# A change to a kernel

A Trainium2 kernel in raw Bass. Each change is traced through the code before it is run; then its result is given, and at the end why.

## The inputs

From the reference program:

~~~python
D_MODEL = 1024
BATCH = 1
SEQ = 512
DEPTH = 2
HEAD_DIM = 64
N_HEADS = D_MODEL // HEAD_DIM
ATTN_DIM = N_HEADS * HEAD_DIM
D_FF = 256 * ((8 * D_MODEL // 3 + 255) // 256)
ROPE_THETA = 10000.0
RMS_EPS = 1e-6
N_A_LAYERS = DEPTH // 2
N_B_LAYERS = DEPTH - N_A_LAYERS
MOBA_BLOCK = 256
MOBA_TOPK = 3
MOBA_Q_CHUNK = 16
DILATED_BRANCHES = ((128, 1), (512, 4), (2048, 16))
N_BRANCHES = len(DILATED_BRANCHES)
N_SUBLAYERS = 3
kernel_name = "yoco_moba_longnet_macaron_adaln"
_drawn_inputs = setup_inputs
def setup_inputs(seed: int = 0) -> dict:
    key = jax.random.key(seed)
    ks = jax.random.split(key, 17)
    D, F = D_MODEL, D_FF
    def w(k, shape, fan_in, gain=1.0):
        return jax.random.normal(k, shape, jnp.float32) * (gain * fan_in ** -0.5)
    def norm_gain(k, shape):
        return 1.0 + 0.05 * jax.random.normal(k, shape, jnp.float32)
    return {
        "x": jax.random.normal(ks[0], (BATCH, SEQ, D), jnp.float32),
        "c": jax.random.normal(ks[1], (BATCH, D), jnp.float32),
        "ada_w": w(ks[2], (DEPTH, D, N_SUBLAYERS * 3 * D), D, 0.5),
        "ada_b": 0.02 * jax.random.normal(ks[3], (DEPTH, N_SUBLAYERS * 3 * D), jnp.float32),
        "norm_g": norm_gain(ks[4], (DEPTH, N_SUBLAYERS, D)),
        "ffn_w_gate": w(ks[5], (DEPTH, 2, D, F), D),
        "ffn_w_up": w(ks[6], (DEPTH, 2, D, F), D),
        "ffn_w_down": w(ks[7], (DEPTH, 2, F, D), F),
        "moba_w_qkv": w(ks[8], (N_A_LAYERS, D, 3 * ATTN_DIM), D),
        "moba_w_o": w(ks[9], (N_A_LAYERS, ATTN_DIM, D), ATTN_DIM),
        "kv_ada_w": w(ks[10], (D, 2 * D), D, 0.5),
        "kv_ada_b": 0.02 * jax.random.normal(ks[11], (2 * D,), jnp.float32),
        "kv_norm_g": norm_gain(ks[12], (D,)),
        "kv_w": w(ks[13], (D, N_BRANCHES * 2 * ATTN_DIM), D),
        "dil_w_q": w(ks[14], (N_B_LAYERS, D, N_BRANCHES * ATTN_DIM), D),
        "dil_w_o": w(ks[15], (N_B_LAYERS, ATTN_DIM, D), ATTN_DIM),
        "final_g": norm_gain(ks[16], (D,)),
    }
def setup_inputs(seed=0):
    import zlib
    import numpy as np
    out = dict(_drawn_inputs(seed))
    spreads = {}
    factors = {'ada_b': 2.789, 'norm_g': 3.48, 'kv_ada_b': 8.0, 'kv_norm_g': 8.0}
    for name, (base, spread) in spreads.items():
        noise = np.random.default_rng([zlib.crc32(name.encode()), seed]).standard_normal(out[name].shape)
        drawn = base * np.exp(spread * noise) if base else spread * noise
        out[name] = __import__('jax').numpy.asarray(drawn.astype(out[name].dtype))
    for name, factor in factors.items():
        out[name] = (out[name] * factor).astype(out[name].dtype)
    return out
~~~

## The kernel

This version passes the check below. Parts that the changes do not touch are left out, as marked.

~~~python
from contextlib import ExitStack
import numpy as np
import concourse.bass as bass
from concourse import mybir
F32 = mybir.dt.float32
F32R = mybir.dt.float32r
BF16 = mybir.dt.bfloat16
ALU = mybir.AluOpType
ACT = mybir.ActivationFunctionType
P = 128
D = 1024
S = 512
F = 2816
HEADS = 16
HD = 64
EPS = 1e-6
KT = D // P
FT = F // P
TT = S // P
G = HEADS // 4
HALF = HD // 2
NB = 3
UNIT = 1024
PAIR = 256
DOWN_KS = (4, 4, 4, 4, 4, 2)
FULL_KS = (4, 4)
# ... lines 27 to 32 left out
UNIT0, PAIR0 = {}, {}
_u = _p = 0
for _name, _n in PHASES:
    UNIT0[_name], PAIR0[_name] = _u, _p
# ... lines 37 to 44 left out
ADA_SLOTS = 4
SUB_BLOCK = (0, 3, 6, 11, 14, 17)
KV_BLOCK = 9
ADA_BLOCKS = 20
# ... lines 49 to 59 left out
OUT_K = 6
OUT_N = OUT_K * P
OUT_SUBSTEPS = {step: (2 * step - 4, 2 * step - 3) for step in range(2, 12)} | {step: (step + 8,) for step in range(12, 16)}
OUT_HIGH = {3: 2, 4: 3, 6: 4, 7: 5, 9: 6, 10: 7, 13: 8}
OUT_LOW = {4: 2, 5: 3, 7: 4, 8: 5, 10: 6, 11: 7, 14: 8}
OUT_ADD = {3: 0, 5: 1, 6: 2, 8: 3, 9: 4, 11: 5, 12: 6}
# ... lines 66 to 72 stand in the diff
        def sem(name):
            return ctx.enter_context(nc.semaphore(name))
        def sb(stack, name, shape, dt=F32):
            return stack.enter_context(nc.sbuf_tensor(name, shape, dt))
        x = sb(ctx, "x", [P, KT, S])
        h_hi = sb(ctx, "h_hi", [P, KT, S], F32R)
        h_lo = sb(ctx, "h_lo", [P, KT, S], F32R)
        w_raw = sb(ctx, "w_raw", [P, 2, UNIT])
        w_hi = sb(ctx, "w_hi", [P, 2, UNIT], F32R)
        w_lo = sb(ctx, "w_lo", [P, 2, UNIT], F32R)
        tmp = sb(ctx, "tmp", [P, 5, S])
# ... lines 84 to 86 left out
        mod = sb(ctx, "mod", [P, ADA_BLOCKS, KT])
        mod_bias = sb(ctx, "mod_bias", [P, ADA_BLOCKS, KT])
        gain = sb(ctx, "gain", [P, 8, KT])
# ... lines 90 to 92 left out
        a_col = sb(ctx, "a_col", [P, KT])
# ... lines 94 to 97 left out
        idle = sb(ctx, "idle", [P, S], BF16)
        with ExitStack() as ffn_space:
            act_hi = sb(ffn_space, "act_hi", [P, FT, S], F32R)
            act_lo = sb(ffn_space, "act_lo", [P, FT, S], F32R)
            silu_g = sb(ffn_space, "silu_g", [P, 2, S])
# ... lines 103 to 108 stand in the diff
            rotated = sb(mixer_space, "rotated", [P, 2, S])
            rot_st = sb(mixer_space, "rot_st", [P, 2, 2, S], F32R)
            v_out = sb(mixer_space, "v_out", [P, 4, TT, 2, HD], F32R)
            q_st = sb(mixer_space, "q_st", [P, 2, NB, S], F32R)
            k_hi = sb(mixer_space, "k_hi", [P, 2, NB, S], F32R)
# ... lines 114 to 126 left out
        ps = ctx.enter_context(nc.psum_tensor("ps", [P, 8, 512], F32))
        flat = ps[:].rearrange("p b n -> p (b n)")
        rb = ps[:, 4, :]
        stat = ps[:, 5, 0:TT]
        ada_ps = flat[:, 6 * 512:6 * 512 + ADA_W]
        scores = flat[:, 4 * 512:4 * 512 + 6 * P]
# ... lines 133 to 138 stand in the diff
        dram_k = {"A": scratch("ka", (G, 1, 2, 2, P, S)), "B": scratch("kb", (G, NB, 2, 2, P, S))}
        dram_v = {"A": scratch("va", (G, 1, 4, P, TT * 2 * HD)), "B": scratch("vb", (G, NB, 4, P, TT * 2 * HD))}
        w_landed = [sem("w_landed0"), sem("w_landed1")]
        w_hi_done = sem("w_hi_done")
        w_lo_done = [sem("w_lo_done0"), sem("w_lo_done1")]
        unit_used = sem("unit_used")
        pair_free = sem("pair_free")
        consts_in, x_in, tables_in = sem("consts_in"), sem("x_in"), sem("tables_in")
        c_ready, setup = sem("c_ready"), sem("setup")
        ada_landed = [sem(f"ada_landed{n}") for n in range(ADA_SLOTS)]
        ada_added = sem("ada_added")
        ada_summed = sem("ada_summed")
        lanes_summed = sem("lanes_summed")
        mod_ready = sem("mod_ready")
        col_ready = sem("col_ready")
        silu_done, act_hi_done, act_lo_done = sem("silu_done"), sem("act_hi_done"), sem("act_lo_done")
        x_first = sem("x_first")
        part_added, tile_done = sem("part_added"), sem("tile_done")
        sq_done, sum_done = sem("sq_done"), sem("sum_done")
        stat_done, rms_done, rinv_done = sem("stat_done"), sem("rms_done"), sem("rinv_done")
        diag_done, rb_done = sem("diag_done"), sem("rb_done")
        xar_done, h_hi_done, h_lo_done = sem("xar_done"), sem("h_hi_done"), sem("h_lo_done")
        rope_done = sem("rope_done")
        q_stored, k_stored, v_stored = sem("q_stored"), sem("k_stored"), sem("v_stored")
# ... lines 163 to 168 stand in the diff
        o_sum_done = sem("o_sum_done")
        ot_done = sem("ot_done")
        att_done = sem("att_done")
        y_done, out_stored = sem("y_done"), sem("out_stored")
        carrier = sem("carrier")
        def classes(ap):
            return ap.rearrange("p (c l) -> p c l", c=4)
        def by_class(ap):
            return ap.rearrange("p (l c) -> p c l", c=4)
        def h_count(name):
            order = ("ffn0", "mixA", "woA", "ffn1", "kv", "ffn2", "mixB", "woB", "ffn3")
            return KT * order.index(name)
        def rope_before(name):
            return {"mixA": 0, "kv": 16, "mixB": 40}[name]
        def w_dma(sp, u, slot, src, first=False):
            if not first:
                sp.wait_ge(w_lo_done[slot], u - slot)
            n = src.shape[1]
            sp.dma_start(w_raw[:, slot, 0:n], src).then_inc(w_landed[slot], 16)
        def w_split_hi(act, u, slot, n=UNIT, first=False):
            act.wait_ge(w_landed[slot], u * 8 - slot * 8 + 16)
            if not first:
                act.wait_ge(unit_used, u - 1)
            nc.scalar.copy(w_hi[:, slot, 0:n], w_raw[:, slot, 0:n]).then_inc(w_hi_done, 1)
        def w_split_lo(eng, u, slot, n=UNIT):
            eng.wait_ge(w_hi_done, u + 1)
            eng.tensor_tensor(w_lo[:, slot, 0:n], w_raw[:, slot, 0:n],
                              w_hi[:, slot, 0:n].bitcast(F32), ALU.subtract).then_inc(w_lo_done[slot], 2)
        def three_passes(out_ap, l_hi, l_lo, r_hi, r_lo, start, stop, skip=False):
            nc.tensor.matmul(out_ap, l_hi, r_hi, start=start, stop=False, skip_group_check=skip)
            nc.tensor.matmul(out_ap, l_hi, r_lo, start=False, stop=False, skip_group_check=skip)
            return nc.tensor.matmul(out_ap, l_lo, r_hi, start=False, stop=stop, skip_group_check=skip)
        def pe_k_tile(bank, slot, k4, in_hi, in_lo, k, last_k):
            for j in range(2):
                cols = slice(k4 * PAIR + j * P, k4 * PAIR + (j + 1) * P)
# ... lines 204 to 215 stand in the diff
        def pe_keep_busy(n, bank=0):
            for _ in range(n):
                nc.tensor.matmul(ps[:, bank, :], idle[:, 0:P], idle[:], start=True, stop=True)
        def pe_stats(pe, r, name=None):
            bank = {"ffn1": 7, "ffn3": 3}.get(name, 0)
            if name is not None:
                if bank == 0:
                    pe.wait_ge(pair_free, PAIR0["ffn3"] + FT + 5 if name == "final" else PAIR0[name] + 1)
                pe_keep_busy(WARM_SUM[name], bank)
            pe.wait_ge(sum_done, 9 * (r + 1))
            for t in range(TT):
                mm = nc.tensor.matmul(stat[:, t:t + 1], tmp[:, 2, t * P:(t + 1) * P], ones[:, 0:1],
                                      start=True, stop=True)
            mm.then_inc(stat_done, 1)
# ... lines 230 to 236 left out
        def pe_ada_sum(pe, block):
            pe.wait_ge(ada_added, block * KT + KT)
            pe.wait_ge(mod_ready, block)
            for n in range(KT):
                cols = slice(n * P, (n + 1) * P)
                mm = nc.tensor.transpose(ada_ps[:, cols], ada_acc[:, cols], ident[:])
            mm.then_inc(ada_summed, 1)
        def pe_pair(pe, u0, pair, bank, ks, in_hi, in_lo, k_ready=None, between=None):
            last_k, k = sum(ks) - 1, 0
            for j, kn in enumerate(ks):
                pe.wait_ge(w_lo_done[j % 2], u0 + j - j % 2 + 2)
                if j == 0:
                    pe.wait_ge(pair_free, pair + 1)
                for k4 in range(kn):
                    if k_ready is not None:
                        k_ready(pe, k)
                    mm = pe_k_tile(bank, j % 2, k4, in_hi, in_lo, k, last_k)
                    k += 1
                mm.then_inc(unit_used, 1)
                if j == 0 and between is not None:
                    between()
# ... lines 258 to 263 left out
            def body(i, block=None):
                for b in range(2):
                    between = (lambda: pe_ada_sum(pe, block)) if block is not None and b == 0 else None
                    pe_pair(pe, i * 4 + u0 + 2 * b, i * 2 + p0 + b, 2 * b, FULL_KS, h_hi, h_lo,
                            h_ready if b == 0 else None, between)
# ... lines 269 to 291 left out
        def pe_out_part(pe, name, n):
# ... lines 293 to 299 left out
            for k in (n % 3 * 2, n % 3 * 2 + 1):
                if tile == 0:
                    pe.wait_ge(h_lo_done, h_count(name) + k + 1)
                cols = slice(k * P, (k + 1) * P)
                mm = three_passes(ps[:, tile % 3, :], w_hi[:, tile % 2, cols], w_lo[:, tile % 2, cols],
# ... lines 305 to 307 left out
        def pe_out_tail(pe, name, tile, k):
            slot, c = tile // 4, (tile % 4 * 2 + k - OUT_K) * P
            if k == OUT_K:
                if tile % 4 == 0:
                    out_unit_ready(pe, name, 8 + slot)
                if tile == 0:
                    pe.wait_ge(h_lo_done, h_count(name) + OUT_K + 1)
# ... lines 315 to 318 left out
            elif tile == 0:
                pe.wait_ge(h_lo_done, h_count(name) + KT)
            mm = three_passes(ps[:, TAIL_BANK[tile % 4], :], w_hi[:, slot, c:c + P], w_lo[:, slot, c:c + P],
                              h_hi[:, k, :], h_lo[:, k, :], k == OUT_K, k == KT - 1)
            if k == KT - 1:
                mm.then_inc(unit_used if tile % 4 == 3 else tile_done, 1)
        def pe_kv(pe):
# ... lines 326 to 339 stand in the diff
            is_a = layer == "A"
            nb = 1 if is_a else NB
            u0, p0, h0 = UNIT0[name], PAIR0[name], h_count(name)
            st0, hd0 = (0, 0) if is_a else (STEPS * G, HEADS)
            def tiles(s):
                return s % 4 + 1 if is_a else 6
            def substep(g, n):
                pair, k = n // KT, n % KT
                unit, bank = n // 4, 2 * (pair % 2)
                if n % 4 == 0:
                    pe.wait_ge(w_lo_done[unit % 2], g * 6 + u0 + unit - unit % 2 + 2)
                if is_a:
                    if k == 0:
                        pe.wait_ge(pair_free, g * 3 + p0 + pair + (2 if pair == 0 else 1))
                    if n < KT:
                        pe.wait_ge(h_lo_done, h0 + k + 1)
                    if pair == 2:
                        mm = pe_k_tile_v(bank, unit % 2, k % 4, k, KT - 1)
                    else:
                        mm = pe_k_tile(bank, unit % 2, k % 4, h_hi, h_lo, k, KT - 1)
                else:
                    if n % 4 == 0:
                        pe.wait_ge(pair_free, g * 3 + p0 + pair + (1 if unit in (0, 2, 4) else 2))
                    for j in range(2):
                        kt = 2 * (n % 4) + j
                        cols = slice(kt * P, (kt + 1) * P)
                        if n < 4:
                            pe.wait_ge(h_lo_done, h0 + kt + 1)
                        mm = three_passes(ps[:, unit % 3, :], w_hi[:, unit % 2, cols],
# ... lines 369 to 491 left out
        def ada_dma(sp, block, k, first=False):
# ... lines 493 to 496 left out
        def ada_add(dve, block, k):
            v, slot = block * KT + k, k % ADA_SLOTS
# ... lines 499 to 509 left out
        def mod_store(dve, block):
# ... lines 511 to 515 left out
            nc.vector.tensor_tensor(mod[:, at, :], mod_sum[:].rearrange("p (o n) -> p o n", o=1),
                                    mod_bias[:, at, :], ALU.add).then_inc(mod_ready, 1)
        NORMS = ("ffn0", "mixA", "ffn1", "kv", "ffn2", "mixB", "ffn3")
        def sum_clear(dve, r):
            dve.wait_ge(stat_done, r)
            nc.vector.memset(tmp[:, 2, :], 0.0).then_inc(sum_done, 1)
        def act_rms(act, r):
            act.wait_ge(stat_done, r + 1)
            nc.scalar.activation(rms[:], stat, ACT.Sqrt, bias=eps[:, 0:1], scale=1.0 / D).then_inc(rms_done, 1)
        def dve_diag(dve, r):
            dve.wait_ge(rms_done, r + 1)
            nc.vector.reciprocal(rinv[:], rms[:]).then_inc(rinv_done, 1)
            dve.wait_ge(rinv_done, r + 1)
            for t in range(TT):
                op = nc.vector.tensor_scalar(diag[:, t, :], ident[:], rinv[:, t:t + 1], None, ALU.mult)
# ... lines 531 to 536 stand in the diff
                                           op1=ALU.mult).then_inc(col_ready, 1)
# ... lines 538 to 550 stand in the diff
                    dve.wait_ge(h_lo_done, h0 + k - 1)
                nc.vector.scalar_tensor_tensor(out=tmp[:, 3 + k % 2, :], in0=x[:, k, :],
                                               scalar=a_col[:, k:k + 1], in1=rb, op0=ALU.mult,
                                               op1=ALU.mult).then_inc(xar_done, 1)
# ... lines 555 to 565 stand in the diff
        def act_residual(act, name, u0, p0, ks, r, res):
            n_u = len(ks)
            def body(i, last):
                for b in range(2):
                    u, p = i * (2 * n_u) + u0 + n_u * b, i * 2 + p0 + b
# ... lines 571 to 573 left out
                    for j in range(2):
# ... lines 575 to 577 left out
                        else:
                            act.wait_ge(pair_free, p + 3)
# ... lines 580 to 585 left out
        def loop_of_two(eng, body, last, unrolled=False):
# ... lines 587 to 592 left out
        def dve_residual(dve, name, u0, p0, ks, r, res, block, factor, col_n, ada_block=None):
# ... lines 594 to 598 left out
            def body(i, last):
# ... lines 600 to 623 left out
        def act_ffn(act, f, r_next):
            name = f"ffn{f}"
            u0, p0 = UNIT0[name], PAIR0[name]
            def body(i, last=False):
                for b in range(2):
                    u, p = i * 4 + u0 + 2 * b, i * 2 + p0 + b
                    act.wait_ge(unit_used, u + 2)
                    act.wait_ge(pair_free, p + 1)
                    nc.scalar.activation(silu_g[:, b, :], ps[:, 2 * b, :], ACT.Silu).then_inc(silu_done, 1)
                    w_split_hi(act, u + 3, 1)
                    act.wait_ge(pair_free, p + 3)
                    t = i * 2 + b
                    t = slice(t, t + 1) if isinstance(t, int) else bass.ds(t, 1)
                    nc.scalar.copy(act_hi[:, t, :], prod[:, b:b + 1, :]).then_inc(act_hi_done, 1)
                    if not (last and b == 1):
                        w_split_hi(act, u + 4, 0)
            w_split_hi(act, u0 + 2, 0)
            with act.Fori(0, FT // 2 - 1) as i:
                body(i)
            body(FT // 2 - 1, last=True)
            act_residual(act, name, u0 + 2 * FT, p0 + FT, DOWN_KS, r_next, (0, 2, 3, 5)[f])
        def dve_ffn(dve, f, r_next, block, col_n):
# ... lines 646 to 659 stand in the diff
                        for k in ADA_BEFORE_PROD[q0 + b]:
                            ada_add(dve, block, k)
                    dve.wait_ge(silu_done, t + FT * f + 1)
                    nc.vector.tensor_tensor(prod[:, b, :], ps[:, 2 * b + 1, :], silu_g[:, b, :],
                                            ALU.mult).then_inc(pair_free, 1)
# ... lines 665 to 667 left out
                    nc.vector.tensor_tensor(act_lo[:, at, :], prod[:, b:b + 1, :],
                                            act_hi[:, at, :].bitcast(F32),
                                            ALU.subtract).then_inc(act_lo_done, 1)
# ... lines 671 to 685 left out
        def sp_ffn(sp, f):
            u0 = UNIT0[f"ffn{f}"]
            block0 = ADA_IN_FFN.get(f)
            def body(i, q0=None, block=None, last=False):
                for b in range(2):
                    for kh in range(2):
                        src = down[f, 0] if last and b == 1 else gate_up[f, i * 2 + b + 1]
                        w_dma(sp, i * 4 + u0 + 2 * b + kh + 2, kh, src[:, kh * UNIT:(kh + 1) * UNIT])
                        if block is not None:
                            k = 2 * (q0 + b) + kh + 2
                            ada_dma(sp, block if k < KT else block + 1, k % KT)
# ... lines 697 to 726 left out
        def rope_multiply(dve, x1, x2, rope_n, halves=(0, 1)):
            if 0 in halves:
                dve.wait_ge(rope_done, rope_n)
            factors = ((x1, cos), (x2, sin), (x2, cos), (x1, sin))
            for half in halves:
                for n in (2 * half, 2 * half + 1):
                    src, table = factors[n]
                    op = nc.vector.tensor_tensor(tmp[:, n, :], ps[:, src, :], table[:], ALU.mult)
            if 1 in halves:
                op.then_inc(pair_free, 1)
        def rope_add(pool, pair, n):
            pool.wait_ge(pair_free, pair + 3)
            pool.wait_ge(rot_lo_done, n)
            nc.gpsimd.tensor_tensor(rotated[:, 0, :], tmp[:, 0, :], tmp[:, 1, :],
                                    ALU.subtract).then_inc(rope_done, 1)
            nc.gpsimd.tensor_tensor(rotated[:, 1, :], tmp[:, 2, :], tmp[:, 3, :],
                                    ALU.add).then_inc(rope_done, 1)
        def rot_high(act, n, busy, busy_n):
            act.wait_ge(rope_done, n * 2 + 2)
            act.wait_ge(busy, busy_n)
            nc.scalar.copy(rot_st[:, 0], rotated[:]).then_inc(rot_hi_done, 1)
        def rot_low(dve, n):
            dve.wait_ge(rot_hi_done, n + 1)
            nc.vector.tensor_tensor(rot_st[:, 1], rotated[:], rot_st[:, 0].bitcast(F32),
                                    ALU.subtract).then_inc(rot_lo_done, 1)
        def rot_store(pool, n, dst, dst_sem):
            pool.wait_ge(rot_lo_done, n + 1)
            pool.sem_inc(carrier, 1)
            pool.dma_start(dst.rearrange("a h p t -> p a h t"), rot_st[:].bitcast(F32)).then_inc(dst_sem, 16)
# ... lines 756 to 759 left out
        def v_high(act, bank, n, used):
            act.wait_ge(unit_used, used)
            act.wait_ge(v_stored, n * 16)
            for half in range(2):
                nc.scalar.copy(v_part(half, 0), v_ps(bank, half)).then_inc(v_hi_done, 1)
        def v_low(dve, bank, n, halves=(0, 1)):
            for half in halves:
                dve.wait_ge(v_hi_done, n * 2 + half + 1)
                op = nc.vector.tensor_tensor(v_part(half, 1), v_ps(bank, half),
                                             v_part(half, 0).bitcast(F32), ALU.subtract)
            if 1 in halves:
                op.then_inc(pair_free, 1)
        def v_store(pool, pair, dst):
            pool.wait_ge(pair_free, pair + 3)
# ... lines 774 to 806 stand in the diff
                w_dma(sp, u0 + j, j, kv_w[j])
# ... lines 808 to 816 stand in the diff
            sp.wait_ge(ada_summed, {"mixA": 8, "kv": 14, "mixB": 20}[name])
            order = 0 if name == "mixA" else 1
            sp.dma_start(cos[:], cos_t[order]).then_inc(tables_in, 16)
# ... lines 820 to 1175 left out
        block = ctx.enter_context(nc.Block())
# ... lines 1177 to 1200 left out
        def _(act):
# ... lines 1202 to 1207 left out
            for n in range(KT):
                if n >= 2:
                    act.wait_ge(sum_done, n)
                nc.scalar.activation(tmp[:, n % 2, :], x[:, n, :], ACT.Square).then_inc(sq_done, 1)
# ... lines 1212 to 1216 left out
            act_norm(act, "mixA", SUB_BLOCK[1])
            act_mixer(act, "mixA")
            act_out_tail(act, "woA", 2)
            act_rms(act, 2)
            act_norm(act, "ffn1", SUB_BLOCK[2])
# ... lines 1222 to 1229 stand in the diff
            act_mixer(act, "mixB")
            act_out_tail(act, "woB", 5)
            act_rms(act, 5)
            act_norm(act, "ffn3", SUB_BLOCK[5])
# ... lines 1234 to 1236 left out
        def _(dve):
# ... lines 1238 to 1240 left out
            nc.vector.memset(a_col[:], 0.0).then_inc(pair_free, 1)
            nc.vector.memset(g_col[:], 0.0).then_inc(pair_free, 1)
# ... lines 1243 to 1251 left out
            col = 1
            dve.wait_ge(pair_free, 2)
# ... lines 1254 to 1258 left out
            dve_mixer(dve, "mixA", SUB_BLOCK[1] + 2, col + 3)
            dve_out_tail(dve, "woA", 2)
            dve_diag(dve, 2)
            dve_norm(dve, "ffn1", 2, SUB_BLOCK[2], 2, col + 4)
            dve_ffn(dve, 1, 3, SUB_BLOCK[2] + 2, col + 5)
# ... lines 1264 to 1271 stand in the diff
            mod_store(dve, ADA_IN_FFN[2] + ADA_LOOPED)
            dve_mixer(dve, "mixB", SUB_BLOCK[4] + 2, col + 10)
            dve_out_tail(dve, "woB", 5)
            dve_diag(dve, 5)
            dve_norm(dve, "ffn3", 5, SUB_BLOCK[5], 5, col + 11)
# ... lines 1277 to 1279 left out
            for k in range(KT):
                nc.vector.scalar_tensor_tensor(out=x[:, k, :], in0=x[:, k, :],
                                               scalar=gain[:, GAIN_FINAL, k:k + 1], in1=rb,
                                               op0=ALU.mult, op1=ALU.mult).then_inc(y_done, 1)
# ... lines 1284 to 1295 left out
        def _(pe):
# ... lines 1297 to 1302 left out
            pe_stats(pe, ROUND["mixA"], "mixA")
            pe_mixer(pe, "mixA")
            pe_stats(pe, ROUND["ffn1"], "ffn1")
# ... lines 1306 to 1313 stand in the diff
            pe_stats(pe, ROUND["ffn3"], "ffn3")
            pe_ffn(pe, 3)
            pe_stats(pe, ROUND["final"], "final")
def class_order():
    return np.arange(S).reshape(S // 4, 4).T.reshape(-1)
# ... lines 1319 to 1335 left out
def pack_pair(w):
    k, n = w.shape
    return w.reshape(k // P, P, n).transpose(1, 0, 2).reshape(P, k // P * n)
def pack_units(pairs):
    packed = np.stack([pack_pair(w) for w in pairs])
    return packed.reshape(len(pairs), P, 2, UNIT).transpose(0, 2, 1, 3).reshape(2 * len(pairs), P, UNIT)
# ... lines 1342 to 1348 left out
def rotary_columns(w):
    return w.reshape(D, 4, 2, HALF).transpose(0, 2, 1, 3).reshape(D, PAIR)
# ... lines 1351 to 1353 left out
def kernel(**inputs):
# ... lines 1355 to 1370 left out
    def group_columns(w, g):
        return w[:, g * PAIR:(g + 1) * PAIR]
    qkv = v["moba_w_qkv"][0].reshape(D, 3, D)
    pairs_a = []
    for g in range(G):
# ... lines 1376 to 1385 stand in the diff
        "x_t": v["x"][0][order].T.reshape(KT, P, S).transpose(1, 0, 2),
        "c_col": columns(v["c"][0]),
        "ada": ada.reshape(KT, P, ADA_BLOCKS, ADA_W).transpose(2, 0, 1, 3),
        "ada_bias": columns(ada_bias),
        "gains": columns(gains),
# ... lines 1391 to 1397 stand in the diff
        "mask_a": m_a.astype(ml_dtypes.bfloat16),
        "mask_b": m_b.astype(ml_dtypes.bfloat16),
        "ident_in": np.eye(P, dtype=np.float32),
# ... lines 1401 to 1411 left out
~~~

## The check

Each version is built for the chip and then run in the instruction-level simulator with its race detector on. The run must end, and the outputs must be finite and agree with the reference within bounds. A version can fail by a data race, a semaphore race, a deadlock, NaN or inf, wrong values, a read of memory that it has not written, or a refusal by the build. The simulator fills memory that was never written with NaN and refuses most reads of bytes that still belong to an earlier tile.

## Change 1, to the kernel above

~~~diff
--- before.py
+++ after.py
@@ -66,7 +66,8 @@
 OUT_IN = {0: (0, 1), 1: (2, 3), 2: (4, 5), 13: (6,)}
 TAIL_BANK = (0, 1, 2, 6)
 WARM_SUM = {"mixA": 10, "ffn1": 17, "kv": 10, "mixB": 10, "ffn3": 17, "final": 13}
-WARM_ROOT, WARM_NORM, WARM_KV = 6, 12, 26
+WARM_ROOT, WARM_NORM = 6, 12
+NEXT_ROWS = ((0, 1), (2, 3), (4, 5), (6, 7))
 def build(nc, x_t, c_col, ada, ada_bias, gains, gate_up, down, mixa_w, kv_w, mixb_w, cos_t, sin_t,
           mask_a, mask_b, ident_in, out):
     with ExitStack() as ctx:
@@ -103,6 +104,12 @@
             prod = sb(ffn_space, "prod", [P, 2, S])
             ada_raw = sb(ffn_space, "ada_raw", [P, ADA_SLOTS, ADA_W])
             ada_acc = sb(ffn_space, "ada_acc", [P, ADA_W])
+        with ExitStack() as kv_space:
+            sb(kv_space, "kv_below", [P, 18 * S])
+            kv_h_hi = sb(kv_space, "kv_h_hi", [P, KT, S], F32R)
+            kv_h_lo = sb(kv_space, "kv_h_lo", [P, KT, S], F32R)
+            next_tmp = sb(kv_space, "next_tmp", [P, 2, S])
+            rb_kept = sb(kv_space, "rb_kept", [P, S])
         with ExitStack() as mixer_space:
             cos = sb(mixer_space, "cos", [P, S])
             sin = sb(mixer_space, "sin", [P, S])
@@ -133,6 +140,7 @@
         pt_ps = flat[:, 6 * 512:6 * 512 + 6 * P]
         O_BANK = {"A": 5, "B": 3}
         OT_BANK = {"A": 7, "B": 3}
+        V_BANK = 4
         def scratch(name, shape):
             return nc.dram_tensor(name, shape, F32, kind="Internal").ap()
         dram_q = {"A": scratch("qa", (G, 1, 2, 2, P, S)), "B": scratch("qb", (G, NB, 2, 2, P, S))}
@@ -163,6 +171,7 @@
         q_landed, k_landed, v_landed = sem("q_landed"), sem("k_landed"), sem("v_landed")
         rot_hi_done, rot_lo_done = sem("rot_hi_done"), sem("rot_lo_done")
         v_hi_done = sem("v_hi_done")
+        rb_kept_done = sem("rb_kept_done")
         s_done, negmax_done, exp_done = sem("s_done"), sem("negmax_done"), sem("exp_done")
         t_done, pt_hi_done, pt_lo_done = sem("t_done"), sem("pt_hi_done"), sem("pt_lo_done")
         pv_done, rd_done, o_done = sem("pv_done"), sem("rd_done"), sem("o_done")
@@ -204,12 +213,12 @@
                 mm = three_passes(ps[:, bank + j, :], w_hi[:, slot, cols], w_lo[:, slot, cols],
                                   in_hi[:, k, :], in_lo[:, k, :], k == 0, k == last_k)
             return mm
-        def pe_k_tile_v(bank, slot, k4, k, last_k):
+        def pe_k_tile_v(bank, slot, k4, k, last_k, in_hi=h_hi, in_lo=h_lo):
             cols = slice(k4 * PAIR, (k4 + 1) * PAIR)
             for t in range(TT):
                 o = ps[:, bank + t // 2, (t % 2) * PAIR:(t % 2 + 1) * PAIR]
                 tokens = slice(t * P, (t + 1) * P)
-                mm = three_passes(o, h_hi[:, k, tokens], h_lo[:, k, tokens],
+                mm = three_passes(o, in_hi[:, k, tokens], in_lo[:, k, tokens],
                                   w_hi[:, slot, cols], w_lo[:, slot, cols],
                                   k == 0 and t % 2 == 0, k == last_k, skip=True)
             return mm
@@ -326,14 +335,21 @@
             u0, p0, h0 = UNIT0["kv"], PAIR0["kv"], h_count("kv")
             def h_ready(pe, k):
                 pe.wait_ge(h_lo_done, h0 + k + 1)
-            with pe.Fori(0, G * NB) as i:
-                pe_pair(pe, i * 4 + u0, i * 2 + p0, 0, FULL_KS, h_hi, h_lo, h_ready)
-                for j in range(2):
-                    pe.wait_ge(w_lo_done[j], i * 4 + u0 + 2 + 2)
+            pe.wait_ge(pair_free, p0 + 2)
+            with pe.Fori(0, G * NB // 2) as i:
+                pe_pair(pe, i * 8 + u0, i * 4 + p0 - 2, 0, FULL_KS, kv_h_hi, kv_h_lo, h_ready)
+                pe_pair(pe, i * 8 + u0 + 2, i * 4 + p0 - 1, 2, FULL_KS, kv_h_hi, kv_h_lo)
+                for j in range(4):
+                    pe.wait_ge(w_lo_done[j % 2], i * 8 + u0 + 4 + j - j % 2 + 2)
                     if j == 0:
-                        pe.wait_ge(pair_free, i * 2 + p0 + 2)
-                    for k4 in range(4):
-                        mm = pe_k_tile_v(2, j, k4, 4 * j + k4, KT - 1)
+                        pe.wait_ge(rb_kept_done, 1)
+                        pe.wait_ge(pair_free, i * 4 + p0 + 2)
+                    for k in (2 * j, 2 * j + 1):
+                        cols = slice(k % 2 * 2 * PAIR, (k % 2 + 1) * 2 * PAIR)
+                        for t in range(TT):
+                            tokens = slice(t * P, (t + 1) * P)
+                            mm = three_passes(ps[:, V_BANK + t, :], kv_h_hi[:, k, tokens], kv_h_lo[:, k, tokens],
+                                              w_hi[:, j % 2, cols], w_lo[:, j % 2, cols], k == 0, k == KT - 1)
                     mm.then_inc(unit_used, 1)
         def pe_mixer(pe, name):
             layer = name[-1]
@@ -531,6 +547,7 @@
             op.then_inc(diag_done, 1)
         def dve_norm(dve, name, r, block, gain_row, col_n):
             h0, view = h_count(name), by_class if name == "mixA" else classes
+            to_hi, to_lo = (kv_h_hi, kv_h_lo) if name == "kv" else (h_hi, h_lo)
             dve.wait_ge(mod_ready, block + 2)
             nc.vector.scalar_tensor_tensor(out=a_col[:], in0=mod[:, block + 1, :], scalar=1.0,
                                            in1=gain[:, gain_row, :], op0=ALU.add,
@@ -538,13 +555,11 @@
             dve.wait_ge(col_ready, col_n)
             dve.wait_ge(rb_done, r + 1)
             dve.wait_ge(unit_used, UNIT0[name])
-            if name == "ffn2":
-                dve.wait_ge(rope_done, rope_before("mixB"))
             def low(k):
                 dve.wait_ge(h_hi_done, h0 + k + 1)
-                nc.vector.scalar_tensor_tensor(out=view(h_lo[:, k, :]), in0=classes(tmp[:, 3 + k % 2, :]),
+                nc.vector.scalar_tensor_tensor(out=view(to_lo[:, k, :]), in0=classes(tmp[:, 3 + k % 2, :]),
                                                scalar=mod[:, block, k:k + 1],
-                                               in1=view(h_hi[:, k, :].bitcast(F32)), op0=ALU.add,
+                                               in1=view(to_hi[:, k, :].bitcast(F32)), op0=ALU.add,
                                                op1=ALU.subtract).then_inc(h_lo_done, 1)
             for k in range(KT):
                 if k >= 2:
@@ -555,11 +570,42 @@
                 if k >= 1:
                     low(k - 1)
             low(KT - 1)
+        def next_col(dve, block, gain_row, col_n):
+            dve.wait_ge(mod_ready, block + 2)
+            dve.wait_ge(xar_done, KT * NORMS.index("ffn2"))
+            dve.wait_ge(rb_kept_done, 1)
+            nc.vector.scalar_tensor_tensor(out=a_col[:], in0=mod[:, block + 1, :], scalar=1.0,
+                                           in1=gain[:, gain_row, :], op0=ALU.add,
+                                           op1=ALU.mult).then_inc(col_ready, 1)
+            dve.wait_ge(col_ready, col_n)
+        def next_rows(dve, block, rows):
+            h0 = h_count("ffn2")
+            def low(k):
+                dve.wait_ge(h_hi_done, h0 + k + 1)
+                nc.vector.scalar_tensor_tensor(out=h_lo[:, k, :], in0=next_tmp[:, k % 2, :],
+                                               scalar=mod[:, block, k:k + 1], in1=h_hi[:, k, :].bitcast(F32),
+                                               op0=ALU.add, op1=ALU.subtract).then_inc(h_lo_done, 1)
+            for k in rows:
+                if k >= 2:
+                    dve.wait_ge(h_lo_done, h0 + k - 1)
+                nc.vector.scalar_tensor_tensor(out=next_tmp[:, k % 2, :], in0=x[:, k, :],
+                                               scalar=a_col[:, k:k + 1], in1=rb_kept[:], op0=ALU.mult,
+                                               op1=ALU.mult).then_inc(xar_done, 1)
+                if k > rows[0]:
+                    low(k - 1)
+            low(rows[-1])
+        def next_high(act, block, rows):
+            x0 = KT * NORMS.index("ffn2")
+            for k in rows:
+                act.wait_ge(xar_done, x0 + k + 1)
+                nc.scalar.activation(h_hi[:, k, :], next_tmp[:, k % 2, :], ACT.Identity,
+                                     bias=mod[:, block, k:k + 1]).then_inc(h_hi_done, 1)
         def act_norm(act, name, block):
             x0, view = KT * NORMS.index(name), by_class if name == "mixA" else classes
+            to_hi = kv_h_hi if name == "kv" else h_hi
             for k in range(KT):
                 act.wait_ge(xar_done, x0 + k + 1)
-                nc.scalar.activation(view(h_hi[:, k, :]), classes(tmp[:, 3 + k % 2, :]), ACT.Identity,
+                nc.scalar.activation(view(to_hi[:, k, :]), classes(tmp[:, 3 + k % 2, :]), ACT.Identity,
                                      bias=mod[:, block, k:k + 1]).then_inc(h_hi_done, 1)
         def split_sizes(ks, j):
             return ks[(j + 2) % len(ks)] * PAIR
@@ -646,14 +692,18 @@
             name = f"ffn{f}"
             u0, p0 = UNIT0[name], PAIR0[name]
             block0 = ADA_IN_FFN.get(f)
-            if f > 0:
+            def space_free():
                 dve.wait_ge(k_stored, 16 * (4 if f == 1 else 16))
                 dve.wait_ge(v_stored, 16 * (4 if f == 1 else 16))
                 dve.wait_ge(q_stored, 16 * (16 if f == 3 else 4))
+            if f == 3:
+                space_free()
             def body(i, q0=None, block=None, summed=None):
                 for b in range(2):
                     u, p, t = i * 4 + u0 + 2 * b, i * 2 + p0 + b, i * 2 + b
                     w_split_lo(dve, u + 2, 0)
+                    if f in (1, 2) and isinstance(i, int) and 2 * i + b == 2 * f - 2:
+                        space_free()
                     if summed is not None and b == 0:
                         mod_store(dve, summed)
                     if block is not None:
@@ -774,33 +824,74 @@
             pool.sem_inc(carrier, 1)
             pool.dma_start(dst.rearrange("j p n -> p j n"),
                            v_out[:].rearrange("p j t a d -> p j (t a d)").bitcast(F32)).then_inc(v_stored, 16)
-        def act_kv(act):
-            u0 = UNIT0["kv"]
-            with act.Fori(0, G * NB) as i:
-                for j in range(3):
-                    w_split_hi(act, i * 4 + u0 + 2 + j, j % 2)
-                rot_high(act, i + rope_before("kv") // 2, k_stored, i * 16 + 64)
-                w_split_hi(act, i * 4 + u0 + 5, 1)
-                v_high(act, 2, i + 4, i * 4 + u0 + 4)
-        def dve_kv(dve):
+        v_both = (v_out[:], q_st[:].rearrange("p l b s -> p (l b s)")[:, 0:4 * TT * 2 * HD]
+                  .rearrange("p (j t a d) -> p j t a d", j=4, t=TT, a=2))
+        def v_both_part(q, half, part):
+            return v_both[q][:, :, 2 * half:2 * half + 2, part, :].rearrange("p j t d -> p t j d")
+        def v_both_ps(q, half):
+            return ps[:, V_BANK + 2 * half:V_BANK + 2 * half + 2, q * PAIR:(q + 1) * PAIR].rearrange(
+                "p t (j d) -> p t j d", j=4)
+        def act_kv(act, block):
+            u0, n0 = UNIT0["kv"], rope_before("kv") // 2
+            def body(i):
+                for j in range(2, 10):
+                    w_split_hi(act, i * 8 + u0 + j, j % 2)
+                    if j in (4, 6):
+                        n = j // 2 - 2
+                        rot_high(act, i * 2 + n + n0, k_stored, i * 32 + 16 * n + 64)
+                act.wait_ge(unit_used, i * 8 + u0 + 8)
+                act.wait_ge(v_stored, i * 32 + 64)
+                for half in range(2):
+                    for q in range(2):
+                        nc.scalar.copy(v_both_part(q, half, 0), v_both_ps(q, half)).then_inc(v_hi_done, 1)
+            act.wait_ge(xar_done, KT * NORMS.index("ffn2"))
+            nc.scalar.copy(rb_kept[:], rb).then_inc(rb_kept_done, 1)
+            for i, rows in enumerate(NEXT_ROWS):
+                body(i)
+                next_high(act, block, rows)
+            with act.Fori(len(NEXT_ROWS), G * NB // 2) as i:
+                body(i)
+        def dve_kv(dve, block, gain_row, col_n):
             u0, p0 = UNIT0["kv"], PAIR0["kv"]
             dve.wait_ge(tables_in, 16 * 3 + 32)
-            with dve.Fori(0, G * NB) as i:
-                w_split_lo(dve, i * 4 + u0 + 2, 0)
-                w_split_lo(dve, i * 4 + u0 + 3, 1)
-                dve.wait_ge(unit_used, i * 4 + u0 + 2)
-                rope_multiply(dve, 0, 1, i * 2 + rope_before("kv"))
-                w_split_lo(dve, i * 4 + u0 + 4, 0)
-                rot_low(dve, i + rope_before("kv") // 2)
-                w_split_lo(dve, i * 4 + u0 + 5, 1)
-                v_low(dve, 2, i + 4)
+            n0 = rope_before("kv") // 2
+            def body(i):
+                for j in range(2, 10):
+                    w_split_lo(dve, i * 8 + u0 + j, j % 2)
+                    n = j // 2 - 2
+                    if j in (4, 6):
+                        rot_low(dve, i * 2 + n + n0)
+                    if j in (3, 5):
+                        dve.wait_ge(unit_used, i * 8 + u0 + j - 1)
+                        rope_multiply(dve, 2 * n + 2, 2 * n + 3, i * 4 + 2 * n + 2 + 2 * n0)
+                for half in range(2):
+                    dve.wait_ge(v_hi_done, i * 4 + 8 + 2 * half + 2)
+                    for q in range(2):
+                        op = nc.vector.tensor_tensor(v_both_part(q, half, 1), v_both_ps(q, half),
+                                                     v_both_part(q, half, 0).bitcast(F32), ALU.subtract)
+                        if half == 1:
+                            op.then_inc(pair_free, 1)
+            for i, rows in enumerate(NEXT_ROWS):
+                body(i)
+                if i == 0:
+                    next_col(dve, block, gain_row, col_n)
+                next_rows(dve, block, rows)
+            with dve.Fori(len(NEXT_ROWS), G * NB // 2) as i:
+                body(i)
         def pool_kv(pool):
             p0 = PAIR0["kv"]
-            with pool.Fori(0, G * NB) as i:
-                n = i + rope_before("kv") // 2
-                rope_add(pool, i * 2 + p0, n)
-                rot_store(pool, n, dram_k["B"].rearrange("g b a h p t -> (g b) a h p t")[i], k_stored)
-                v_store(pool, i * 2 + p0 + 1, dram_v["B"].rearrange("g b j p n -> (g b) j p n")[i])
+            with pool.Fori(0, G * NB // 2) as i:
+                for q in range(2):
+                    n = i * 2 + q + rope_before("kv") // 2
+                    rope_add(pool, i * 4 + p0 + q, n)
+                    rot_store(pool, n, dram_k["B"].rearrange("g b a h p t -> (g b) a h p t")
+                              .rearrange("(n q) a h p t -> n q a h p t", q=2)[i, q], k_stored)
+                for q in range(2):
+                    pool.wait_ge(pair_free, i * 4 + p0 + 2 + q + 3)
+                    pool.sem_inc(carrier, 1)
+                    pool.dma_start(dram_v["B"].rearrange("g b j p n -> (g b) j p n")
+                                   .rearrange("(n q) j p e -> n q j p e", q=2)[i, q].rearrange("j p n -> p j n"),
+                                   v_both[q].rearrange("p j t a d -> p j (t a d)").bitcast(F32)).then_inc(v_stored, 16)
         def sp_kv(sp):
             u0 = UNIT0["kv"]
             for j in range(2):
@@ -808,9 +899,11 @@
             load_tables(sp, "kv")
             for j in (2, 3):
                 w_dma(sp, u0 + j, j % 2, kv_w[j])
-            with sp.Fori(1, G * NB) as i:
-                for j in range(4):
-                    w_dma(sp, i * 4 + u0 + j, j % 2, kv_w[i * 4 + j])
+            for j in range(4, 8):
+                w_dma(sp, u0 + j, j % 2, kv_w[j])
+            with sp.Fori(1, G * NB // 2) as i:
+                for j in range(8):
+                    w_dma(sp, i * 8 + u0 + j, j % 2, kv_w[i * 8 + j])
         def load_tables(sp, name):
             sp.wait_ge(unit_used, UNIT0[name])
             sp.wait_ge(sq_done, 8 * (ROUND[name] + 1))
@@ -1222,8 +1315,7 @@
             act_ffn(act, 1, 3)
             act_rms(act, 3)
             act_norm(act, "kv", KV_BLOCK)
-            act_kv(act)
-            act_norm(act, "ffn2", SUB_BLOCK[3])
+            act_kv(act, SUB_BLOCK[3])
             act_ffn(act, 2, 4)
             act_rms(act, 4)
             act_norm(act, "mixB", SUB_BLOCK[4])
@@ -1264,8 +1356,7 @@
             dve_diag(dve, 3)
             dve_norm(dve, "kv", 3, KV_BLOCK, GAIN_KV, col + 6)
             mod_store(dve, ADA_IN_FFN[1] + ADA_LOOPED)
-            dve_kv(dve)
-            dve_norm(dve, "ffn2", 3, SUB_BLOCK[3], 3, col + 7)
+            dve_kv(dve, SUB_BLOCK[3], 3, col + 7)
             dve_ffn(dve, 2, 4, SUB_BLOCK[3] + 2, col + 8)
             dve_diag(dve, 4)
             dve_norm(dve, "mixB", 4, SUB_BLOCK[4], 4, col + 9)
@@ -1306,8 +1397,6 @@
             pe_ffn(pe, 1)
             pe_stats(pe, ROUND["kv"], "kv")
             pe_kv(pe)
-            pe.wait_ge(pair_free, PAIR0["ffn2"] + 1)
-            pe_keep_busy(WARM_KV)
             pe_ffn(pe, 2)
             pe_stats(pe, ROUND["mixB"], "mixB")
             pe_mixer(pe, "mixB")
@@ -1376,10 +1465,12 @@
         pairs_a += [rotary_columns(group_columns(qkv[:, 0], g)), rotary_columns(group_columns(qkv[:, 1], g)),
                     group_columns(qkv[:, 2], g)]
     kv = v["kv_w"].reshape(D, NB, 2, D)
-    pairs_kv = []
-    for g in range(G):
-        for b in range(NB):
-            pairs_kv += [rotary_columns(group_columns(kv[:, b, 0], g)), group_columns(kv[:, b, 1], g)]
+    units_kv = []
+    for n in range(0, G * NB, 2):
+        two = [(m // NB, m % NB) for m in (n, n + 1)]
+        units_kv.append(pack_units([rotary_columns(group_columns(kv[:, b, 0], g)) for g, b in two]))
+        values = np.concatenate([group_columns(kv[:, b, 1], g) for g, b in two], axis=1)
+        units_kv.append(pack_pair(values).reshape(P, 4, UNIT).transpose(1, 0, 2))
     dq = v["dil_w_q"][0].reshape(D, NB, D)
     pairs_b = [rotary_columns(group_columns(dq[:, b], g)) for g in range(G) for b in range(NB)]
     arrays = {
@@ -1391,7 +1482,7 @@
         "gate_up": gate_up,
         "down": down,
         "mixa_w": np.concatenate([pack_units(pairs_a), pack_out(v["moba_w_o"][0])]),
-        "kv_w": pack_units(pairs_kv),
+        "kv_w": np.concatenate(units_kv),
         "mixb_w": np.concatenate([pack_tiles(pairs_b), pack_out(v["dil_w_o"][0])]),
         "cos_t": cos_t.astype(np.float32),
         "sin_t": sin_t.astype(np.float32),
~~~

### Trace

1. The diff in order.
- Constants: `WARM_KV` goes, `NEXT_ROWS` comes.
- `kv_space`: `kv_below`, `kv_h_hi`, `kv_h_lo`, `next_tmp`, `rb_kept`. Also `V_BANK = 4` and `rb_kept_done`.
- `pe_k_tile_v`: default input arguments.
- `pe_kv`: 6 trips of two K pairs (banks 0-3) and one double V (banks 4-7).
- `dve_norm`/`act_norm`: kv writes the new buffers; a `rope_done` wait is removed.
- `next_col`, `next_rows`, `next_high`: the ffn2 norm, spread over kv.
- `dve_ffn`: the store waits move into `body` for f = 1, 2.
- `act_kv`, `dve_kv`, `pool_kv`, `sp_kv`: 8 units per trip, V through `v_both`.
- Main: the ffn2 norms and the PE warm-up are removed.
- Host: `units_kv` packing.

2. Layout in bytes from the shared base. Mixer: cos 0, sin 2048, `rotated` 4096, `rot_st` 8192, `v_out` 16384, `q_st` 24576 to 36864. `kv_below` is 18*512*4 = 36864, so `kv_h_hi` starts exactly after `q_st`: 36864-53248, `kv_h_lo` to 69632, `next_tmp` to 73728, `rb_kept` to 75776. The ffn area reaches at least 98304, so the peak does not grow. `v_both[1]` takes 2048 of `q_st`'s 3072 elements. No live kv buffers overlap.

3. Do the new buffers overwrite ffn1's `act_hi`/`act_lo` (0-90112) while PE reads them? `dve.wait_ge(unit_used, UNIT0[name])` precedes every kv norm write; ACT follows `xar_done`, and the `rb_kept` copy waits for `xar_done` at 8*4 = 32, the end of the kv norm. Ordered.

4. `pair_free` arithmetic. Two memset increments put the count at p0+2 on entry to kv. Each trip adds rope0, rope1, v q0, v q1. Bank 0 in trip i waits (4i+p0-2)+1 = 4i+p0-1, which is rope0 of trip i-1. Bank 2 waits 4i+p0, which is rope1. V waits 4i+p0+2, both v's of trip i-1. Trip 0 has p0+2 up front. Trip 5 ends at p0+26 = PAIR0["ffn2"]+2, from 24 pairs as before (12 trips of 2). Pool waits 4i+p0+3, +4, +5, +6: matching.

5. PSUM banks 4-7. Bank 4 is `rb`: DVE's reads end before `xar_done` 32, and ACT's copy signals `rb_kept_done`, which PE waits for before V. Bank 5 (`stat`) was read by `act_rms`, upstream of `rb_done`. Banks 6-7 (`ada_ps`): could `mod_store` still be reading? V needs `w_lo_done[0]` for unit u0+4, which DVE issues in `dve_kv`, after `mod_store`. That function's final add depends on the lane sum; its first lines are left out, but the sum is consumed before the split. In ffn2, `pe_ada_sum` waits for `ada_added`, increments DVE issues after its last V reads, which themselves follow ACT's. The Trainium skill's PSUM page makes a shared bank and quadrant between engines a collision; here ACT's half 1 uses banks 6-7 while DVE's half 0 uses 4-5, and DVE enters a half only after both its `v_hi_done` increments.

6. Run kv trip 0. ACT: hi 2, 3, 4, `rot_high` 0, hi 5, 6, `rot_high` 1, hi 7, 8, 9, v. DVE: lo 2, 3, `unit_used` u0+2, rope on banks 0,1 (j=3, n=-1, `rope_done` 16), lo 4, `rot_low`, lo 5, `unit_used` u0+4, rope on banks 2,3 (n=0, `rope_done` 18), lo 6, `rot_low`, lo 7-9, v. ACT's hi 5 needs `unit_used` u0+4, so PE must finish unit u0+3, whose lo precedes it. `rot_high` 0 needs Pool's add after rope0, which needs only lo 3 and PE. Hi 9 needs all V units, whose splits 4-7 exist. Could this cycle? PE's V waits only on the preceding trip's V. No cycle.

7. Counts. `v_hi_done`: mixA leaves 8; DVE waits 4i+10 and 4i+12; at i=5, 30 and 32, equal to 8+24. `v_stored`: 64+32i before overwriting. `k_stored`: 64+32i+16n guards the single `rot_st`. `rotated` is guarded by `rot_lo_done` n. Each matches one producer.

8. Does V packing agree? `pack_pair(values)` is [P, 8*512]; unit j holds k = 2j, 2j+1, 512 columns each, and PE slices `k % 2 * 512`. Each bank t receives 512 fp32 columns, one full bank, with `start` at k=0. `v_both_ps` takes q*256 columns, four heads of 64. The K units come from `pack_units` of two rotary pairs: units 0-1, then 2-3. The sequence m = n, n+1 agrees with the `(n q)` DRAM indices.

9. ffn2 norm. `next_rows` puts k in `next_tmp` slot k%2; reuse at k=2 waits `h_lo_done` h0+1, and `low` has waited for ACT's `h_hi_done`. Eight increments of `xar_done`, `h_hi_done`, `h_lo_done` are kept, so mixB's counts hold. `h_hi`/`h_lo` are free, since kv now reads its own copies. `a_col` is rewritten after xar 32. `mod_ready` 13 is the wait the removed call made. ACT's `next_high` follows body(i) on both engines, so the interleave cannot cross.

10. Removed `rope_done` wait: may DVE later write `tmp` while Pool reads it? The last `rot_low` waits for `rot_hi_done`, and `rot_high` waited for both rope adds. Closed transitively, for ACT's writes too.

11. Moved store waits in ffn2. Tiles t=0, 1 of `act_hi` lie on cos and sin, last read by DVE's rope before its own `prod`; ACT's copy waits for `pair_free`. Tiles 0, 1 of `act_lo` lie on `kv_h_hi`, which PE finished before ffn2's first units. Tile 4 reaches `rot_st`, tile 8 `v_out`, tile 12 `q_st`, all DMA sources. `space_free` runs at t=2 provided `i` is the Python integer 1 there. If that trip were inside a Fori, the wait would vanish and race. The calls are left out; the first ADA block lacks a `summed` predecessor, which fits integer trips 0 and 1. For f=1 it runs at t=0, if that trip too is an integer, before any `prod`.

12. Weights. `sp_kv` issues 0-7, then 8 per trip: 48 units, unchanged. The last ACT/DVE trip splits u0+48 and u0+49, as did the removed loop, and `act_ffn` starts at +2. ffn2's PE pairs wait for PAIR0+1 and +2 themselves, so the removed warm-up wait loses nothing.

13. Weighing: no printed line shows a fault. The riskiest access is PE's V write into bank 4 over `rb`, closed by `pe.wait_ge(rb_kept_done, 1)`. What remains is the unseen calls of `body`, on which `space_free` depends. The forecast is a pass.

Verdict before the run: it passes the check (chance of passing: 78 in 100).

### Result

The version passed the check.

## Why change 1 passed

A near version failed with a data race:

~~~text
PsumBankConflict: PSUM bank conflict (core 0): DVE READ(ps) and the earlier Activation READ(ps) both use PSUM bank 4, partitions 0-31, and nothing orders them: the earlier instruction is Activation instruction #501 and engine DVE is only synchronized with Activation instructions through #499.
Prior Instruction I-2954 : ACT TensorCopy out=[dt.float32r@q_st_set:[[3072, 128], [128, 2], [512, 4], [1, 64]]] in=[dt.float32@ps_set+2304:[[4096, 128], [512, 2], [1, 256]]]  update:S[v_hi_done]++1
[cut]
~~~

From that version to this one (the hunks that bear on the fault; 14 others are left out):

~~~diff
--- before.py
+++ after.py
@@ -799,12 +842,19 @@
                 act.wait_ge(unit_used, i * 8 + u0 + 8)
                 act.wait_ge(v_stored, i * 32 + 64)
-                for q in range(2):
-                    for half in range(2):
+                for half in range(2):
+                    for q in range(2):
                         nc.scalar.copy(v_both_part(q, half, 0), v_both_ps(q, half)).then_inc(v_hi_done, 1)
-        def dve_kv(dve):
+            act.wait_ge(xar_done, KT * NORMS.index("ffn2"))
+            nc.scalar.copy(rb_kept[:], rb).then_inc(rb_kept_done, 1)
+            for i, rows in enumerate(NEXT_ROWS):
+                body(i)
+                next_high(act, block, rows)
+            with act.Fori(len(NEXT_ROWS), G * NB // 2) as i:
+                body(i)
+        def dve_kv(dve, block, gain_row, col_n):
             u0, p0 = UNIT0["kv"], PAIR0["kv"]
             dve.wait_ge(tables_in, 16 * 3 + 32)
             n0 = rope_before("kv") // 2
-            with dve.Fori(0, G * NB // 2) as i:
+            def body(i):
                 for j in range(2, 10):
                     w_split_lo(dve, i * 8 + u0 + j, j % 2)
@@ -815,10 +865,18 @@
                         dve.wait_ge(unit_used, i * 8 + u0 + j - 1)
                         rope_multiply(dve, 2 * n + 2, 2 * n + 3, i * 4 + 2 * n + 2 + 2 * n0)
-                for q in range(2):
-                    for half in range(2):
-                        dve.wait_ge(v_hi_done, i * 4 + 8 + 2 * q + half + 1)
+                for half in range(2):
+                    dve.wait_ge(v_hi_done, i * 4 + 8 + 2 * half + 2)
+                    for q in range(2):
                         op = nc.vector.tensor_tensor(v_both_part(q, half, 1), v_both_ps(q, half),
                                                      v_both_part(q, half, 0).bitcast(F32), ALU.subtract)
-                    op.then_inc(pair_free, 1)
+                        if half == 1:
+                            op.then_inc(pair_free, 1)
+            for i, rows in enumerate(NEXT_ROWS):
+                body(i)
+                if i == 0:
+                    next_col(dve, block, gain_row, col_n)
+                next_rows(dve, block, rows)
+            with dve.Fori(len(NEXT_ROWS), G * NB // 2) as i:
+                body(i)
         def pool_kv(pool):
             p0 = PAIR0["kv"]
~~~

The easiest place to break is the evacuation of the double V result, which ACT and DVE both read from banks 4 to 7. `v_both_ps` gives half 0 banks 4 and 5, and half 1 banks 6 and 7, for either q.

The near version ran q outside half on both engines, and DVE waited `i * 4 + 8 + 2 * q + half + 1`. After ACT's first copy, DVE could read bank 4 for q 0 while ACT's third copy read bank 4 for q 1. The message fits: the prior copy reads `ps_set+2304`, which is 4*512+256, so half 0 and q 1. It is #501, and DVE is synchronized only through #499. The DVE instruction is not printed; likely it is the q 0, half 0 subtraction.

Here half is the outer loop, and `dve.wait_ge(v_hi_done, i * 4 + 8 + 2 * half + 2)` admits DVE to a half only after both ACT copies of it. At i=0 the thresholds are 10 and 12, counting from 8. ACT may then be in banks 6 and 7 while DVE is in 4 and 5.

The deciding rule is in the message and the PSUM skill page: two engines on one bank and quadrant collide, reads against reads included. The page says such reads mostly return wrong data on trn2; neither version's chip run is shown (not run).

The trace in hindsight. The forecast was right. Step 5 decided it: "DVE enters a half only after both its `v_hi_done` increments", with step 7's waits 4i+10 and 4i+12, which recount correctly. Step 13 ranked the write over `rb` as riskiest; `rb_kept_done` does order it, though the near run failed at the V reads.

One false statement, in step 6: "PE's V waits only on the preceding trip's V". The code also waits on `w_lo_done` for each V unit and on `rb_kept_done`; neither makes a cycle.

Step 11 rested on the left-out calls of `body`, and step 5 partly on the left-out start of `mod_store`. The pass settles both for the simulator.

To carry over. When two engines evacuate the same PSUM banks in several sub-tiles, map each loop index to banks and check that the second engine's wait covers every read of a bank by the first, since column-disjoint reads still collide.
